# A change to a kernel

A Trainium2 kernel in Tile. Each change is traced through the code before it is run; then its result is given, and at the end why.

## The inputs

From the reference program:

~~~python
D_MODEL = 1024
BATCH = 1
SEQ = 512
DEPTH = 2
DEC_BATCH = 8
DEC_SEQ = 16
PAST_LEN = 256
CHUNK = 64
N_PREV_CHUNKS = 8
WINDOW = N_PREV_CHUNKS * CHUNK
BAND = (N_PREV_CHUNKS + 1) * CHUNK
N_HEADS = 8
HEAD_DIM = 64
ATTN_W = N_HEADS * HEAD_DIM
CONV_W = 512
CONV_K = 3
REL_CLIP = 128
N_REL = 2 * REL_CLIP + 1
D_FF = 2816
EPS = 1e-6
NEG_INF = -1e30
IN_COLS = 3 * CONV_W + 3 * ATTN_W + 2 * D_MODEL
kernel_name = "hybrid_shortconv_chunkband_macaron_step"
_drawn_inputs = setup_inputs
def setup_inputs(seed: int = 0) -> dict:
    key = jax.random.key(seed)
    ks = jax.random.split(key, 24)
    f32 = jnp.float32
    kv_rows = min(WINDOW, PAST_LEN)
    def nrm(k, shape, scale):
        return jax.random.normal(k, shape, f32) * scale
    def gain(k, shape):
        return 1.0 + 0.02 * jax.random.normal(k, shape, f32)
    return {
        "x_prompt": nrm(ks[0], (BATCH, SEQ, D_MODEL), 1.0),
        "x_sample": nrm(ks[1], (DEC_BATCH, DEC_SEQ, D_MODEL), 1.0),
        "cache_k": nrm(ks[2], (DEPTH, DEC_BATCH, kv_rows, N_HEADS, HEAD_DIM), 1.0),
        "cache_v": nrm(ks[3], (DEPTH, DEC_BATCH, kv_rows, N_HEADS, HEAD_DIM), 1.0),
        "state_conv": nrm(ks[4], (DEPTH, DEC_BATCH, CONV_K - 1, CONV_W), 1.0),
        "norm_ffn1": gain(ks[5], (DEPTH, D_MODEL)),
        "w_ffn1_gu": nrm(ks[6], (DEPTH, D_MODEL, 2 * D_FF), D_MODEL ** -0.5),
        "w_ffn1_down": nrm(ks[7], (DEPTH, D_FF, D_MODEL), D_FF ** -0.5),
        "norm_mix": gain(ks[8], (DEPTH, D_MODEL)),
        "w_in": nrm(ks[9], (DEPTH, D_MODEL, IN_COLS), D_MODEL ** -0.5),
        "b_gate": nrm(ks[10], (DEPTH, 2 * D_MODEL), 0.02),
        "w_conv": nrm(ks[11], (DEPTH, CONV_K, CONV_W), CONV_K ** -0.5),
        "rel_bias": nrm(ks[12], (DEPTH, N_HEADS, N_REL), 0.1),
        "w_conv_out": nrm(ks[13], (DEPTH, CONV_W, D_MODEL), CONV_W ** -0.5),
        "w_attn_out": nrm(ks[14], (DEPTH, ATTN_W, D_MODEL), ATTN_W ** -0.5),
        "w_o": nrm(ks[15], (DEPTH, D_MODEL, D_MODEL), D_MODEL ** -0.5),
        "norm_ffn2": gain(ks[16], (DEPTH, D_MODEL)),
        "w_ffn2_gu": nrm(ks[17], (DEPTH, D_MODEL, 2 * D_FF), D_MODEL ** -0.5),
        "w_ffn2_down": nrm(ks[18], (DEPTH, D_FF, D_MODEL), D_FF ** -0.5),
        "norm_final": gain(ks[19], (D_MODEL,)),
    }
def setup_inputs(seed=0):
    import zlib
    import numpy as np
    out = dict(_drawn_inputs(seed))
    spreads = {}
    factors = {'norm_ffn1': 3.304,
     'b_gate': 29.241,
     'rel_bias': 20.466,
     'norm_ffn2': 5.412,
     'norm_final': 8.049}
    for name, (base, spread) in spreads.items():
        noise = np.random.default_rng([zlib.crc32(name.encode()), seed]).standard_normal(out[name].shape)
        drawn = base * np.exp(spread * noise) if base else spread * noise
        out[name] = __import__('jax').numpy.asarray(drawn.astype(out[name].dtype))
    for name, factor in factors.items():
        out[name] = (out[name] * factor).astype(out[name].dtype)
    return out
~~~

## The kernel

This version passes the check below. Parts that the changes do not touch are left out, as marked.

~~~python
from contextlib import ExitStack
import numpy as np
import concourse.bass as bass
import concourse.tile as tile
from concourse import mybir
from concourse._compat import with_exitstack
from concourse.masks import make_identity
F32 = mybir.dt.float32
F32R = mybir.dt.float32r
AF = mybir.ActivationFunctionType
ALU = mybir.AluOpType
PSUM = bass.MemoryType.PSUM
P = 128
HP = P // 2
# ... lines 15 to 18 left out
TS = 16
T = SEQ + NB * TS
# ... lines 21 to 27 left out
KT = D // P
# ... lines 29 to 36 left out
USEG = 2 + TS
NP = KT // 2
# ... lines 39 to 59 left out
    at = 0
# ... lines 61 to 65 left out
    at, n = chunk_at(name, j)
    return n == 4 and at + n < FT
def ffn_order(name):
    chunks, plain = FFNS[name]
    out, held, j0 = [], [], 0
    for n in chunks:
        ms = list(range(KT)) if held else []
        step = max(2, -(-KT // n))
        for j in range(j0, j0 + n):
            out.append(("std" if j < plain else "gu", j))
            if ms and by_seven(name, held[0]):
                for _ in range((ROWS if n > 2 else (1, 1)).count(j - j0)):
                    out.append(("rows", (ms[:4], held)))
# ... lines 79 to 87 left out
def mixer_order():
    mix = lambda *rows: ("mix", rows)
# ... lines 90 to 93 left out
    out += gates[:2] + [("co", m) for m in range(4)] + gates[2:4] + [("rows", ("co", (4, 5, 6, 7)))]
    for i in range(2):
        out += [gates[4 + i], ("ao", 2 * i), ("ao", 2 * i + 1)]
    out += gates[6:] + [("rows", ("ao", (4, 5, 6, 7)))]
# ... lines 98 to 100 left out
def stages():
# ... lines 102 to 107 left out
    def ffn(name):
        held = 0
        for what, a in ffn_order(name):
# ... lines 111 to 119 left out
            elif what == "rows":
# ... lines 121 to 128 left out
    for l in range(L):
# ... lines 130 to 132 left out
        for what, _ in mixer_order():
            if what in ("mix", "rows"):
# ... lines 135 to 149 left out
def trunk(ctx: ExitStack, tc: tile.TileContext, xin, wst, small, pbias, samplebias, kcache, vcache, gfin,
          yout, yrows, ko, vo, co):
    nc = tc.nc
    PE, DVE, ACT, POOL, SP = nc.tensor, nc.vector, nc.scalar, nc.gpsimd, nc.sync
# ... lines 154 to 159 left out
    ps = ExitStack()
# ... lines 161 to 168 left out
    ORDERED = {mybir.EngineType.PE, mybir.EngineType.DVE, mybir.EngineType.Activation}
# ... lines 170 to 189 left out
    inner, at = set(), 0
# ... lines 191 to 199 left out
    sums, pool, spool = {}, [None], [None]
    lent, lean, at = {}, set(), 0
    for name, (_, units) in zip([f"{k}{l}" for l in range(L) for k in "amb"], stages()):
# ... lines 203 to 207 left out
        lean.update(ns[slice(*LEAN.get(name, (FREE, None)))])
    def lend(n):
        z = lent[n] = pool[0].tile([P, 2, HT], F32, tag="cap", name=f"lent{n}", bufs=6).rearrange(
            "p a b -> p (a b)")[:, h1]
        POOL.dma_start(z, wst[n][:, h1])
        POOL.dma_start(z, wst[n + 1][:, h1], accum_op=ALU.add)
    def lend_one(n):
        z = lent[n] = apart[0].tile([P, CH // 2], F32, tag="one", name=f"one{n}", bufs=2)
        POOL.dma_start(z, wst[n][:, h1])
        POOL.dma_start(z, wst[n + 1][:, h1], accum_op=ALU.add)
    def load(i):
        while len(raws) <= i:
# ... lines 220 to 225 left out
            SP.dma_start(raw, wst[n])
# ... lines 227 to 229 left out
    h1, h2 = slice(0, CH // 2), slice(CH // 2, CH)
    whole = slice(0, CH)
    sources = {}
    def source(i):
        if i >= len(slabs):
            return None
        if i not in sources:
            kind, n, arg = slabs[i]
            ra = load(n)
            if kind == "plain":
                sources[i] = [(ra, slice(0, arg))]
# ... lines 241 to 273 left out
                else:
                    sources[i] = [(rb, h2)]
        return sources[i]
    pending = []
    def prep(i):
        if i < len(ready) or i >= len(slabs):
            return
        assert i == len(ready)
        parts = source(i)
        hi = wp.tile([P, CH], F32R, tag="whi", name=f"whi{i}", bufs=3)
        lo = wp.tile([P, CH], F32R, tag="wlo", name=f"wlo{i}", bufs=3)
        ready.append((hi, lo))
        o = 0
        for src, c in parts:
            d = slice(o, o + c.stop - c.start)
            o = d.stop
            ACT.copy(hi[:, d], src[:, c])
            pending.append((lo[:, d], src[:, c], hi[:, d]))
    def flush():
        for lo, src, hi in pending:
            DVE.tensor_tensor(out=lo, in0=src, in1=hi.bitcast(F32), op=ALU.subtract)
        pending.clear()
    used = [0]
    def slab(hold=False):
        flush()
        i = used[0]
        used[0] += 1
        while len(ready) < min(i + 2, len(slabs)):
            prep(len(ready))
            flush()
        prep(i + 2)
        if not hold:
            flush()
        return ready[i], slabs[i]
    def ahead():
        source(len(ready))
    def begin():
        prep(used[0] + 2)
    def quiet():
        used[0] += 1
        return ready[used[0] - 1]
    def chunk():
        return slab()[0]
    hold = [False]
    class Tiles:
        def __init__(self):
            self.cur = None
            self.at = self.n = 0
        def take(self):
            if self.at == self.n:
                self.cur, (kind, _, width) = slab(hold[0])
                assert kind == "plain"
                self.at, self.n = 0, width // P
            j = self.at
            self.at += 1
            return tuple(c[:, j * P : (j + 1) * P] for c in self.cur)
    tiles = Tiles()
    def soon():
        return tc.high_priority(offset=300)
    def seed(ps, m, scale):
        ACT.activation(two(ps), halves(x[m]), AF.Copy, scale=scale)
    def multiply(ps, ws, xs, first, last, seeded=False):
        (wh, wl), (xh, xl) = ws, xs
        for j, (w, x) in enumerate(((wh, xh), (wh, xl), (wl, xh))):
            for a in range(2):
                PE.matmul(ps[:, a, :HT], w, x[a] if isinstance(x, tuple) else x[:, a * HT : (a + 1) * HT],
                          start=first and j == 0 and not seeded, stop=last and j == 2,
                          skip_group_check=seeded)
    def steps(ps, ops, at=(), seeded=False):
        n = len(ops)
        for k, (xh, xl) in enumerate(ops):
            if k in at:
                at[k]()
            multiply(ps, tiles.take(), (xh, xl), k == 0, k == n - 1, seeded)
            yield
    def product(ps, ops, at=(), seeded=False):
        for _ in steps(ps, ops, at, seeded):
            pass
    def block(ps, s, half, ops, ks, start, stop):
        for kp in ks:
            w = [z[:, (half * NP + kp) * P : (half * NP + kp + 1) * P] for z in s]
            xh, xl = ops(kp)
            for j, (a, b) in enumerate(((w[0], xh), (w[0], xl), (w[1], xh))):
                PE.matmul(ps, a, b, start=start and kp == 0 and j == 0,
                          stop=stop and kp == NP - 1 and j == 2, skip_group_check=True)
    sm = cp.tile([P, NSM], F32, name="sm")
    for c in (slice(O_G1, O_G1 + KT), slice(O_G1 + KT, NSM)):
        ACT.dma_start(sm[:, c], small[:, c])
    ident = cp.tile([P, P], F32, name="ident")
    make_identity(nc, ident)
    ones = cp.tile([P, 1], F32, name="ones")
    POOL.memset(ones, 1.0)
    fold = cp.tile([P, HP], F32, name="fold")
    POOL.tensor_tensor(out=fold, in0=ident[:, :HP], in1=ident[:, HP:], op=ALU.add)
    epst = cp.tile([P, 1], F32, name="epst")
    POOL.memset(epst, EPS)
    early = cp.tile([P, 1], F32, name="early")
    less, less1 = (cp.tile([P, n * KT], F32, name=f"less{n}") for n in (L, 1))
    for z, o in ((less, O_GM), (less1, O_G1)):
        POOL.tensor_scalar(out=z, in0=sm[:, o : o + z.shape[1]], scalar1=-1.0, scalar2=None, op0=ALU.mult)
    x = [xp.tile([P, T], F32, name=f"x{k}") for k in range(KT)]
    for k in range(KT):
        SP.dma_start(x[k], xin[:, k, :])
        if k == 0:
            raws.append(wp.tile([P, CH], F32, tag="raw", name="raw0", bufs=3))
        if k % 2 == 0:
            c = slice(k * P, (k + 2) * P)
            SP.dma_start(raws[0][:, c], wst[0][:, c])
    def norm(name, goff, ssum, keep):
        out = []
        for k in range(KT):
            g = sm[:, goff + k : goff + k + 1]
            hi = hp.tile([P, T], F32R, tag="hhi", name=f"hhi{name}_{k}")
            lo = hp.tile([P, T], F32R, tag="hlo", name=f"hlo{name}_{k}")
            ACT.activation(hi, x[k], AF.Copy, scale=g)
            DVE.scalar_tensor_tensor(out=lo, in0=x[k], scalar=g, in1=hi.bitcast(F32),
                                     op0=ALU.mult, op1=ALU.subtract)
            out.append((hi, lo))
        for k in range(KT):
            if k == 0:
                ACT.activation(ssum, x[k], AF.Square)
            else:
                sq = tmp(f"sq{name}_{k}")
                ACT.activation(sq, x[k], AF.Square)
                DVE.tensor_tensor(out=ssum, in0=ssum, in1=sq, op=ALU.add)
        st = Stats(name, False)
        st.caps, st.rr = (keep.tile([P, T], F32, name=f"{n}{name}") for n in ("caps", "rr"))
        def sums():
            st.sums([ssum], st.bank)
            st.roots()
            st.turn(ssum, st.r)
        def spread():
            st.spread([pr(f"nbc{name}_{a}")[:, :HT] for a in range(2)], ssum, st.rr)
        return out, st, (sums, spread)
    class Stats:
        def __init__(self, name, halved=True):
            self.name, self.halved = name, halved
            self.s = sp.tile([P, NT], F32, tag="nrms", name=f"nrms{name}", bufs=3)
            self.r = sp.tile([P, NT], F32, tag="ninv", name=f"ninv{name}", bufs=2)
        def sums(self, parts, ps):
            self.ps = ps
            for c in range(NT):
                self.column(ps[:, c : c + 1], parts, c)
        def column(self, out, parts, c, start=True, stop=True):
            for i, z in enumerate(parts):
                for o in range(0, P, 32):
                    t = c * P + o
                    if self.halved:
                        t = o // HP * z.shape[1] // 2 + c * HP + o % HP
                    PE.matmul(out[o : o + 32], z[:, t : t + 32], ones[:, 0:1],
                              start=start and i == 0, stop=stop and i == len(parts) - 1)
        def roots(self):
            ACT.activation(self.s, self.ps[:, :NT], AF.Sqrt, bias=epst[:, 0:1], scale=1.0 / D)
            DVE.reciprocal(self.r, self.s)
        def turn(self, out, r):
            n = out.shape[1] // P
            DVE.tensor_tensor(out=out[:, : n * HP].rearrange("p (c t) -> p c t", c=n),
                              in0=fold.unsqueeze(1).to_broadcast([P, n, HP]),
                              in1=r.unsqueeze(2).to_broadcast([P, n, HP]), op=ALU.mult)
        @staticmethod
        def rows(ps, turned):
            for i in range(2):
                q = slice(i * HP, (i + 1) * HP)
                PE.matmul(ps[i], ones[q].to_broadcast([HP, P]), turned[q, : ps[i].shape[1]], start=True, stop=True)
        def spread(self, ps, turned, out):
            self.rows(ps, turned)
            z = out.rearrange("p (i t) -> p i t" if self.halved else "p (c i t) -> p i c t", i=2,
                              **({} if self.halved else {"t": HP}))
            for i in range(2):
                ACT.copy(z[:, i], ps[i] if self.halved else ps[i].rearrange("p (c t) -> p c t", t=HP))
    def scaled(out, ps, rr):
        DVE.tensor_tensor(out=halves(out), in0=two(ps), in1=halves(rr), op=ALU.mult)
    class Expand(Stats):
# ... lines 447 to 454 left out
        def final(self, m, square=True, late=False):
# ... lines 456 to 470 left out
            B = E[:, 0:3:2] if not odd else halves(tmp(f"xb{n}")) if late else O[:, 3:5]
# ... lines 472 to 507 left out
        def plain(self, m):
# ... lines 509 to 523 left out
            c = slice(kp % 2 * HT, (kp % 2 + 1) * HT)
# ... lines 525 to 530 left out
        def mixed(self, kp):
            n = f"{self.name}_{kp}"
            hi, lo = self.ops[kp]
            (e1, e2), (o1, o2) = ([x[2 * kp + i][:, c] for c in (slice(0, HT), slice(HT, T))] for i in range(2))
# ... lines 535 to 586 left out
    def opening(fp, name, goff, n, pairs, tails):
# ... lines 588 to 592 left out
        for k in range(KT):
            h.append(ex.plain(k))
            c = slice(k * P, (k + 2) * P)
# ... lines 596 to 600 left out
        mixed = [z for kp in range(NP) for z in [ex.mixed(kp)] * 2]
        made = {2: (0, 1, 2), 3: (3,), 4: (4,), 5: (5, 6), 6: (7,)}
        us, gs, ps = [], [], []
# ... lines 604 to 624 left out
        at = {2: {4: begun}, 3: {1: lambda: ex.spread([att(f"nbc{name}_{a}")[:, :HT] for a in range(2)])}}
# ... lines 626 to 664 left out
    def seven(n, bank, X, c1, u2, c5, first, second, third, last):
        def new(i):
            return bank(f"m{i}{n}")[:, :HT]
        def mul(ps, s, half, x, start):
            for ks in (range(NP // 2), range(NP // 2, NP)):
# ... lines 670 to 702 left out
    def gate_up(fp, n, ex, first, tails, put, j, pair, later, at, halve):
# ... lines 704 to 710 left out
        every, most, end = range(NP), range(NP - 1), range(NP - 1, NP)
        g, u = tmp(f"g{n}"), tmp(f"u{n}")
        t1, t2 = slice(0, HT), slice(HT, T)
        both = cap("c1_")
# ... lines 715 to 835 left out
    class Pair:
# ... lines 837 to 839 left out
        def product(self, n, u, g, hi, lo, held=None):
            if self.E is None:
# ... lines 842 to 844 left out
                at, kinds = slice(0, 2), (X11, XT5)
            else:
                z = self.O = self.fp.tile([P, 5, HT], F32, name=f"do{n}", tag="odd", bufs=1)
                DVE.tensor_tensor(out=z[:, 3:5], in0=halves(u), in1=halves(g), op=ALU.mult)
                at, kinds = slice(3, 5), (X21, X22)
# ... lines 850 to 870 left out
        def odd(self, u):
            A, B = self.A, self.B
# ... lines 873 to 891 left out
        def keep(self, kinds, hi, lo):
            for i, kind in enumerate(kinds):
                c = slice(i * HT, (i + 1) * HT)
# ... lines 895 to 920 left out
    def down_rows(fp, n, ms, pairs, tails, later):
        A, B = (acc(f"d{i}{n}") for i in "ab")
        a, b = ([z[:, u, :HT] for u in range(2)] for z in (A, B))
        c = [att(f"dc{n}_{u}")[:, :HT] for u in range(2)]
        t1, t2 = slice(0, HT), slice(HT, T)
        second = ms[0] > 0
        def mul(ps, s, half, kind, start):
            for u in range(2):
                for i, pair in enumerate(pairs):
                    kp = half * NP + 2 * u + i
                    wh, wl = (z[:, kp * P : (kp + 1) * P] for z in s)
                    xh, xl = pair.X[kind]
                    for j, (w, y) in enumerate(((wh, xh), (wh, xl), (wl, xh))):
                        PE.matmul(ps[u], w, y, start=start and i == 0 and j == 0,
                                  stop=i == 1 and j == 2, skip_group_check=True)
# ... lines 936 to 941 left out
        def stage(name, ps, scale=0.5):
# ... lines 943 to 949 left out
        def send(z, r, cols):
            for u in range(2):
                POOL.dma_start(x[ms[2 * u + r]][:, cols], z[:, u], accum_op=ALU.add)
        def take(ps, r, cols, scale=0.5):
# ... lines 954 to 993 left out
    def ffn(name, fp, ex, goff, after, end=False):
# ... lines 995 to 1029 left out
        mode = ExitStack()
# ... lines 1031 to 1039 left out
        for what, a in ffn_order(name):
            if what == "gu" and a == free:
                order({mybir.EngineType.PE})
# ... lines 1043 to 1046 left out
            if what == "gu":
                pair = None
                if by_seven(name, a):
                    i, odd = divmod(a - chunk_at(name, a)[0], 2)
                    if not odd:
                        at = chunk_at(name, a)[0]
                        rows = at and by_seven(name, at - 1)
                        pairs[a] = Pair(fp, f"{name}_{a}", i, later, TURNS[i if rows else i + 2])
# ... lines 1055 to 1061 left out
            if what == "rows":
# ... lines 1063 to 1105 left out
    def mixer(l, after):
        with tc.tile_pool(name=f"yp{l}", bufs=1, reuse_waits="tile") as yp, \
# ... lines 1108 to 1115 left out
            t1, t2 = slice(0, HT), slice(HT, T)
# ... lines 1117 to 1122 left out
            with tc.tile_pool(name=f"mp{l}", bufs=2, reuse_waits="tile") as mp:
# ... lines 1124 to 1151 left out
                def others():
# ... lines 1153 to 1163 left out
                    POOL.dma_start(co[l], cn)
                    yield from gate_pair(0)
                with tc.manual_schedule(engines={mybir.EngineType.PE}):
# ... lines 1167 to 1192 left out
    class Operands:
        def __init__(self, l, pool, h, first, second):
            self.l, self.h = l, h
            self.ts = [tuple(pool.tile([P, 3, HT], F32R, name=f"t{i}{l}_{kp}") for i in ("hi", "lo"))
                       for kp in range(NP)]
            self.a = [halves(z) for z in first]
            self.b = [halves(second[kp % len(second)]) for kp in range(NP)]
            t1, t2 = slice(0, HT), slice(HT, T)
# ... lines 1201 to 1227 left out
    def outputs(l, gp, X, st, cs, ycp, yas, sigmoid, gates):
        rr, t1, t2 = st.rr, slice(0, HT), slice(HT, T)
# ... lines 1230 to 1237 left out
        every = range(NP)
# ... lines 1239 to 1367 left out
        def rows(name, ms, first, mid=None, late=None, end=False, defer=False):
            n = f"{name}{l}_{ms[0]}"
            gs = [gates[m + (KT if name == "ao" else 0)] for m in ms]
            B, A = (acc(f"r{i}{n}") for i in "ba")
# ... lines 1372 to 1374 left out
            def mul(ps, s, half, k, start):
                for u in range(2):
                    for i in range(2):
                        kp = half * NP + 2 * u + i
                        wh, wl = (z[:, kp * P : (kp + 1) * P] for z in s)
                        xh, xl = kind(name, i, k)
                        for j, (w, x_) in enumerate(((wh, xh), (wh, xl), (wl, xh))):
                            PE.matmul(ps[u], w, x_, start=start and i == 0 and j == 0,
                                      stop=i == 1 and j == 2, skip_group_check=True)
# ... lines 1384 to 1460 left out
        rows("co", (4, 5, 6, 7), None)
# ... lines 1462 to 1471 left out
        rows("ao", (4, 5, 6, 7), None, lambda: given(1, 3), None, True)
# ... lines 1473 to 1478 left out
    def attention(l, h, norms, stats, ops, mp, yas, ycp, both, others):
# ... lines 1480 to 1482 left out
        NQ = SEQ // P
        KS = PAST + TS
        bd = mp.tile([P, NB, npair, 2 * TS], F32, name=f"bd{l}", bufs=1)
        POOL.memset(bd, 0.0)
        ks = mp.tile([P, npair, NB * TS], F32, name=f"ks{l}", bufs=1)
        qa, ka = {}, {}
        def qk(p):
            q = qa[p] = mp.tile([P, T], F32, name=f"q{l}_{p}", tag="q")
            k = ka[p] = mp.tile([P, T], F32, name=f"k{l}_{p}", tag="k")
            def queries():
                DVE.scalar_tensor_tensor(out=q, in0=q, scalar=HD ** -0.5, in1=rr, op0=ALU.mult, op1=ALU.mult)
                for e in range(2):
                    r = slice(e * HD, (e + 1) * HD)
                    POOL.tensor_copy(bd[r, :, p, e * TS : (e + 1) * TS],
                                     q[r, SEQ:].rearrange("p (b t) -> p b t", b=NB))
            def keys():
                POOL.dma_start(ko[l, :, p, :], k)
                POOL.tensor_copy(ks[:, p, :], k[:, SEQ:])
# ... lines 1501 to 1509 left out
        norms.bank = pr(f"nps{l}")
        pv = [att(f"pv{l}_{i}") for i in range(nt - 1)] + [pr(f"pv{l}_{nt - 1}")]
        for c in range(KT // 2):
            wh, wl = chunk()
            for kk in range(2):
# ... lines 1515 to 1517 left out
                for t in range(nt):
                    for j, (w, xx) in enumerate(((wh, xh), (wh, xl), (wl, xh))):
                        PE.matmul(pv[t], xx[:, t * P : (t + 1) * P],
# ... lines 1521 to 1524 left out
        for t in (nt - 1, *range(nt - 1)):
            ACT.activation(vs[t], pv[t], AF.Copy, scale=rc[:, t : t + 1])
            POOL.dma_start(vo[l, t], vs[t])
        vnew = vs[NQ]
        for make, kp in ((ops.early, 0), (ops.early, 1), (ops.early, 2), (ops.late, 0), (ops.early, 3),
                         (ops.late, 1), (ops.late, 2), (ops.late, 3)):
            make(kp)
        for i, _ in enumerate(qk(0)):
            if i == 3:
                for kp in range(NP):
# ... lines 1535 to 1538 left out
        def scores(p):
            heads = [2 * p + e for e in range(2)]
            bias, ss, st = [], [], []
            for hh in heads:
                n = f"{l}_{hh}"
                bias.append(mp.tile([P, SEQ], F32, name=f"bias{n}", tag="bias"))
                POOL.dma_start(bias[-1], pbias[l, hh])
                POOL.memset(bias[-1][0:CHUNK, SEQ - CHUNK :], NEG)
# ... lines 1547 to 1549 left out
            for rows in ((3,), (1,), (0, 2)):
                pss = [(pr if rows == (1,) else att)(f"pss{l}_{hh}_{rows[0]}") for hh in heads]
                spans, o = [], 0
                for i in rows:
                    spans.append((i, slice(o, o + (i + 1) * P)))
                    o = spans[-1][1].stop
                for i, c in spans:
                    for e in range(2):
                        r = slice(e * HD, (e + 1) * HD)
                        PE.matmul(pss[e][:, c], qa[p][r, i * P : (i + 1) * P], ka[p][r, : (i + 1) * P],
# ... lines 1560 to 1578 left out
        at = {j: sum(width[i] for i in order[:n]) for n, j in enumerate(order)}
        turned = {}
        def turn(p, first=None):
            if p not in turned:
                turned[p] = [mp.tile([P, offs[-1] + SEQ], F32, name=f"pt{l}_{2 * p + e}", tag="pt")
                             for e in range(2)]
            pt = turned[p]
            def blocks(ps, e, js):
                s = weights[2 * p + e]
                n = 0
                for j in js:
                    for i in range(j, NQ):
                        PE.transpose(ps[:, n : n + P], s[:, offs[i] + j * P : offs[i] + (j + 1) * P], ident)
                        n += P
            def take(copy, e, js, ps):
                n = sum(width[j] for j in js)
                with soon():
                    copy(pt[e][:, at[js[0]] : at[js[0]] + n], ps[:, :n])
            parts = ((0,), (DVE.tensor_copy,) * 2), ((1, 3), (DVE.tensor_copy, ACT.copy))
            if first is not None:
                parts = (((3, 2), (DVE.tensor_copy, ACT.copy)),) if first else (
                    parts[0], ((1,), (ACT.copy, DVE.tensor_copy)))
            for js, copies in parts:
                for e in range(2):
                    ps = (pr if first and not e else att)(f"ptp{l}_{2 * p + e}_{js[0]}")
                    blocks(ps, e, js)
                    take(copies[e], e, js, ps)
            if first is not None:
                return
            ps = pr(f"ptp{l}_{2 * p}_2")
            for e in range(2):
                blocks(ps[:, e * width[2] :], e, (2,))
            for e in range(2):
                take(DVE.tensor_copy, e, (2,), ps[:, e * width[2] :])
        def values(p):
            pt = turned.pop(p)
            py = att(f"py{l}_{p}")
            for j in range(NQ):
                for e in range(2):
                    hh = 2 * p + e
                    PE.matmul(py[e * HD : (e + 1) * HD, j * P :], vs[j][:, hh * HD : (hh + 1) * HD],
                              pt[e][:, at[j] : at[j] + width[j]], start=j == 0, stop=j == NQ - 1)
            with soon():
                ACT.copy(yas[:, p, 0:SEQ], py)
        fill(2)
        scores(0)
        fill(15)
        scores(1)
        fill(4)
        turn(0, 0)
        fill(2)
        turn(0, 1)
        fill(2)
        values(0)
        fill(6)
        scores(2)
        for p in range(1, npair):
            if p + 1 < npair:
                fill(6)
                turn(p)
                fill(8 if p + 2 < npair else 11)
                values(p)
                if p + 2 < npair:
                    scores(p + 2)
            else:
                turn(p)
                fill(6)
                values(p)
        sbias = mp.tile([P, KS], F32, name=f"sbias{l}", bufs=1)
        POOL.dma_start(sbias, samplebias[l])
        G = 2
        held = {}
        def sscores(b):
            n = f"{l}_{b}"
            kcs = []
            for e, tag in enumerate("qk"):
                kc = mp.tile([P, T], F32, name=f"kc{n}_{e}", tag=tag)
                kcs.append(kc[:, : npair // 2 * KS].rearrange("p (a k) -> p a k", k=KS))
                SP.dma_start(kcs[e][:, :, :PAST], kcache[l, b, :, e * npair // 2 : (e + 1) * npair // 2])
            vraw = mp.tile([P, offs[-1] + SEQ], F32, name=f"vc{n}", tag="s")
            vraw = vraw[:, : 2 * AW].rearrange("p (a k) -> p a k", a=2)
            SP.dma_start(vraw, vcache[l, b])
            rows = slice(b * TS, (b + 1) * TS)
            vn = mp.tile([P, SEQ], F32, name=f"vn{n}", tag="bias")[:, :AW]
            POOL.memset(vn, 0.0)
            SP.dma_start(vn[:TS], vnew[rows])
            for e, kc in enumerate(kcs):
                POOL.tensor_copy(kc[:, :, PAST:], ks[:, e * npair // 2 : (e + 1) * npair // 2, rows])
            pss = att(f"spss{n}")[:, :KS]
            for p in range(npair):
                PE.matmul(pss[32 * p : 32 * p + 32], bd[:, b, p, :], kcs[2 * p // npair][:, p % (npair // 2), :],
                          start=True, stop=True)
            box = mp.tile([P, offs[-1] + SEQ], F32, name=f"ss{n}", tag="pt")
            s = box[:, :KS]
            POOL.memset(box[:, KS + 2 * P : KS + 3 * P], 0.0)
            st = mp.tile([P, 2, NQ], F32, name=f"sst{n}", tag="st", bufs=4)
            with soon():
                DVE.tensor_tensor_reduce(out=s, in0=pss, in1=sbias, scale=1.0, scalar=NEG,
                                         op0=ALU.add, op1=ALU.max, accum_out=st[:, 0, 0:1])
                softmax(s, st, [(0, KS)])
            held[b] = box, st, vraw, vn
        def weights_of(n, box):
            s = box[:, :KS]
            pt = box[:, KS : KS + 2 * P].rearrange("p (a b) -> p a b", a=2)
            pn = box[:, KS + 2 * P : KS + 3 * P]
            ptp = att(f"sptp{n}")
            for j in range(2):
                PE.transpose(ptp[:, j * P : (j + 1) * P], s[:, j * P : (j + 1) * P], ident)
            PE.transpose(ptp[:TS, 2 * P : 3 * P], s[:, PAST:], ident)
            with soon():
                ACT.copy(pt, ptp[:, : 2 * P].rearrange("p (a b) -> p a b", a=2))
                DVE.tensor_copy(pn[:TS], ptp[:TS, 2 * P : 3 * P])
        def svalues(n, box, st, vraw, vn):
            pt = box[:, KS : KS + 2 * P].rearrange("p (a b) -> p a b", a=2)
            pn = box[:, KS + 2 * P : KS + 3 * P]
            yx = mp.tile([P, P], F32, name=f"yx{n}", tag="yx")
            pys = att(f"spy{n}")[:, :P]
            for j, (w, v) in enumerate(((pn, vn), (pt[:, 0], vraw[:, 0]), (pt[:, 1], vraw[:, 1]))):
                for p in range(npair):
                    r = slice(32 * p, 32 * p + 32)
                    PE.matmul(pys[r], w[:, r], v[:, p * P : (p + 1) * P], start=j == 0, stop=j == 2)
            with soon():
                ACT.activation(yx, pys, AF.Copy, scale=st[:, 1, 0:1])
            return yx
        def give(group, yxs):
            ptx = att(f"ptx{l}_{group[0]}")
            for i, yx in enumerate(yxs):
                PE.transpose(ptx[:, i * P : (i + 1) * P], yx, ident)
            c0, c1 = SEQ + group[0] * TS, SEQ + (group[-1] + 1) * TS
            for e in range(2):
                r = slice(e * HD, (e + 1) * HD)
                with soon():
                    (ACT.copy if e else DVE.tensor_copy)(
                        yas[r, :, c0:c1].rearrange("p a (b t) -> p a b t", b=G),
                        ptx[r, : G * P].rearrange("p (b a e t) -> p a b e t", b=G, a=npair, e=2)[:, :, :, e, :])
        for b in range(G):
            sscores(b)
        for b in range(0, NB + G, G):
            fill(9 if b < NB else 5)
            if b:
                give(done, yxs)
            if b == NB:
                break
            done = range(b, b + G)
            for c in done:
                weights_of(f"{l}_{c}", held[c][0])
            fill(7)
            yxs = [svalues(f"{l}_{c}", *held.pop(c)) for c in done]
            if b + G < NB:
                for c in done:
                    sscores(c + G)
        fill(KT * KT)
    def softmax(s, st, parts):
        n = len(parts)
        with soon():
            DVE.tensor_scalar(out=st[:, 0, :n], in0=st[:, 0, :n], scalar1=-1.0, scalar2=None, op0=ALU.mult)
        for i, (o, w) in enumerate(parts):
            ACT.activation(s[:, o : o + w], s[:, o : o + w], AF.Exp, bias=st[:, 0, i : i + 1],
                           accum_out=st[:, 1, i : i + 1])
        with soon():
            DVE.reciprocal(st[:, 1, :n], st[:, 1, :n])
    def conv(l, c, pair, upper, c5, rr2, cn, y):
        n = f"{l}_{c}"
        t1, t2 = slice(0, HT), slice(HT, T)
        ct = tmp(f"ct{n}")
        u = tp.tile([P, UW], F32, name=f"u{n}", tag="t")
        samp = lambda z: z[:, SEQ:].rearrange("p (b t) -> p b t", b=NB)
        us = u[:, 2 + SEQ :].rearrange("p (b t) -> p b t", b=NB)
        first, half = upper(ct)
# ... lines 1748 to 1754 left out
        POOL.memset(u[:, 0:2], 0.0)
        o = O_ST + (l * CT + c) * NB * 2
        POOL.tensor_copy(us[:, :, 0:2], sm[:, o : o + NB * 2].rearrange("p (b t) -> p b t", b=NB))
        yield from pair(f"cv{c}", first, lambda pa: add(y[:, t2], pa, c5), third,
                        lambda pa: minus(u[:, 2 : 2 + HT], pa, ct[:, t1]))
        POOL.tensor_copy(cn[:, c, 0:2], u[:, SEQ : SEQ + 2])
        POOL.tensor_copy(cn[:, c, 2:].rearrange("p (b t) -> p b t", b=NB), us[:, :, TS:])
        wc = [sm[:, O_WC + (l * 3 + j) * CT + c :][:, 0:1] for j in range(3)]
        ACT.activation(y[:, :SEQ], u[:, 0:SEQ], AF.Copy, scale=wc[0])
        ACT.activation(samp(y), us[:, :, 0:TS], AF.Copy, scale=wc[0])
        for j in (1, 2):
            DVE.scalar_tensor_tensor(out=y[:, :SEQ], in0=u[:, j : j + SEQ], scalar=wc[j],
                                     in1=y[:, :SEQ], op0=ALU.mult, op1=ALU.add)
            DVE.scalar_tensor_tensor(out=samp(y), in0=us[:, :, j : j + TS], scalar=wc[j],
                                     in1=samp(y), op0=ALU.mult, op1=ALU.add)
    class Final:
# ... lines 1771 to 1775 left out
        def all(self, ops):
# ... lines 1777 to 1780 left out
            SP.dma_start(self.g, gfin)
            rr = pool[0].tile([P, T], F32, tag="cap", name="frr", bufs=6)[:, :FEAT]
            st, nb = self.st, FEAT // P
            self.rows = [[pr(f"prow{i}{h}") for h in range(2)] for i in range(2)]
# ... lines 1785 to 1806 left out
            self.rows.append([att(f"prow2{h}") for h in range(2)])
# ... lines 1808 to 1835 left out
        def product(self, m, ops, ws):
            self.pd = att(f"pdf{m}")[:, :FEAT]
            for k, ((xh, xl), (wh, wl)) in enumerate(zip(ops, ws)):
                for j, (w, z) in enumerate(((wh, xh), (wh, xl), (wl, xh))):
                    PE.matmul(self.pd, w[:, m * P : (m + 1) * P], z[:, :FEAT], start=k == 0 and j == 0,
# ... lines 1841 to 1848 left out
        def turned(self, i):
            c = slice(FEAT + i * P, FEAT + (i + 1) * P)
            for m in range(KT):
                h, o = divmod(m, KT // 2)
                PE.matmul(self.rows[i][h][:, o * P : (o + 1) * P], x[m][:, c], ident, is_transpose=True,
                          start=o == 0, stop=False, skip_group_check=True)
        def half(self, i, h, ops, ws):
            tokens = slice(FEAT + i * P, FEAT + (i + 1) * P)
            c = slice(h * D // 2, (h + 1) * D // 2)
            for k, ((xh, xl), (wh, wl)) in enumerate(zip(ops, ws)):
                for j, (z, w) in enumerate(((xh, wh), (xl, wh), (xh, wl))):
                    PE.matmul(self.rows[i][h], z[:, tokens], w[:, c], start=False,
                              stop=k == len(ops) - 1 and j == 2, skip_group_check=True)
        def column(self, i, o):
            return self.root[:, 3 * i + o :][:, 0:1]
        def square(self, i, h):
            ACT.activation(tmp(f"sqr{i}{h}")[:, : D // 2], self.rows[i][h], AF.Square,
# ... lines 1866 to 1873 left out
        def ahead(self, i):
            c = slice(0, D // 2)
            DVE.tensor_tensor(out=self.y[i][:, c], in0=self.rows[i][0], in1=self.g[:, c], op=ALU.mult)
        def scaled(self, i, h, n=1):
            w = D // 2 // n
            for o in range(n):
                c = slice(h * D // 2 + o * w, h * D // 2 + (o + 1) * w)
                DVE.scalar_tensor_tensor(out=self.y[i][:, c], in0=self.rows[i][h][:, o * w : (o + 1) * w],
                                         scalar=self.column(i, 2), in1=self.g[:, c],
                                         op0=ALU.mult, op1=ALU.mult)
                SP.dma_start(yrows[i][:, c], self.y[i][:, c])
        def rest(self, i, n=1):
            w = D // 2 // n
            for o in range(n):
                c = slice(o * w, (o + 1) * w)
                ACT.activation(self.y[i][:, c], self.y[i][:, c], AF.Copy, scale=self.column(i, 2))
                (ACT if o == n - 1 and i else SP).dma_start(yrows[i][:, c], self.y[i][:, c])
        def out(self, k, rr):
# ... lines 1892 to 1894 left out
            SP.dma_start(yout[:, k], z)
# ... lines 1896 to 1919 left out
def _stream(i):
# ... lines 1921 to 1927 left out
    for l in range(L):
        def ffn(name, gu, down):
# ... lines 1930 to 1932 left out
            for what, a in ffn_order(name):
# ... lines 1934 to 1943 left out
                elif what == "rows":
# ... lines 1945 to 1958 left out
        rows = {"q": q, "k": k, "B": _cols(B), "C": _cols(C), "V": _cols(V), "g": _cols(g),
                "co": _cols(i["w_conv_out"][l]), "ao": _cols(i["w_attn_out"][l]), "o": _cols(i["w_o"][l])}
        held = []
        for what, m in mixer_order():
            if what == "v":
                out.append(v.reshape(KT // 2, 2, P, AW).transpose(0, 2, 1, 3).reshape(-1, P, CH))
            elif what == "mix":
                out.append(chunks(held))
                held = []
                out.append(chunks([rows[name][a][o::2] for name, a in m for o in range(2)]))
            elif what == "rows":
# ... lines 1970 to 1972 left out
                out.append(chunks([rows[name][a][o::2] for r in range(2) for o in range(2)
                                   for a in ms[2 * r : 2 * r + 2]]))
            else:
                held.append(rows[what][m])
# ... lines 1977 to 1979 left out
def _layout(inputs):
    i = {n: np.asarray(a) for n, a in inputs.items()}
    tok = np.concatenate([i["x_prompt"].reshape(SEQ, D), i["x_sample"].reshape(NB * TS, D)])
# ... lines 1983 to 1991 left out
    q = np.arange(TS)[:, None]
    sbias = i["rel_bias"][:, :, np.clip(q + PAST - np.arange(PAST + TS), -CLIP, CLIP) + CLIP]
    sbias = sbias.reshape(L, P, PAST + TS)
# ... lines 1995 to 2005 left out
def kernel(**inputs):
# ... lines 2007 to 2025 left out
    return (
        c(tok[:SEQ]).reshape(1, SEQ, D),
        c(tok[SEQ:]).reshape(NB, TS, D),
# ... lines 2029 to 2031 left out
        c(kk[:, SEQ:]).reshape(L, NB, TS, H, HD),
        c(vv[:, SEQ:]).reshape(L, NB, TS, H, HD),
        c(cc[:, 1:]),
    )
~~~

## The check

Each version is built for the chip and then run in the instruction-level simulator with its race detector on. The run must end, and the outputs must be finite and agree with the reference within bounds. A version can fail by a data race, a semaphore race, a deadlock, NaN or inf, wrong values, a read of memory that it has not written, or a refusal by the build. The simulator fills memory that was never written with NaN and refuses most reads of bytes that still belong to an earlier tile. Tile gives a tile its slot at its first write; tiles of one tag take their slots in the order in which the code first writes them, while other ready work may be reordered; a deadlock over slots is found when the kernel is built.

## Change 1, to the kernel above

~~~diff
--- before.py
+++ after.py
@@ -354,8 +354,9 @@
             w = [z[:, (half * NP + kp) * P : (half * NP + kp + 1) * P] for z in s]
             xh, xl = ops(kp)
             for j, (a, b) in enumerate(((w[0], xh), (w[0], xl), (w[1], xh))):
-                PE.matmul(ps, a, b, start=start and kp == 0 and j == 0,
-                          stop=stop and kp == NP - 1 and j == 2, skip_group_check=True)
+                for c in (slice(0, HP), slice(HP, P)):
+                    PE.matmul(ps, a[c], b[c], start=start and kp == 0 and j == 0 and c.start == 0,
+                              stop=stop and kp == NP - 1 and j == 2, skip_group_check=True)
     sm = cp.tile([P, NSM], F32, name="sm")
     for c in (slice(O_G1, O_G1 + KT), slice(O_G1 + KT, NSM)):
         ACT.dma_start(sm[:, c], small[:, c])
~~~

### Trace

1. The diff has one hunk, in `block`. The single `PE.matmul(ps, a, b, ...)` of each product becomes a loop over `c in (slice(0, HP), slice(HP, P))`, issuing matmuls on `a[c]` and `b[c]`. `start` gains `and c.start == 0`; `stop` keeps its old expression. It touches SBUF weights `s`, operands from `ops(kp)`, and one PSUM destination `ps`. No tag, pool or allocation changes.

2. Shapes. `P = 128` and `HP = P // 2 = 64`. `w[0]` and `w[1]` are 128-column slices of `[P, CH]` tiles, so `a[c]` is `[64, 128]`. `b[c]` has 64 partitions, and both operands start at partition 0 or at 64. `T = 512 + 8*16 = 640`; with `HT` used as half of T, a moving width is 320, under the 512 limit. F32R dtypes are unchanged. Is a contraction of 64 legal at those starts? The printed `scores` already slices `qa[p][r, ...]` and `ka[p][r, ...]` with `HD = 64` in the same way, and the Trainium skill's page on TensorE permits row positions at multiples of 32. The operands agree on their start partition, so the instruction form holds.

3. Arithmetic. Are any contraction rows dropped or doubled? Rows 0..63 and rows 64..127 partition 0..127 exactly once, so each pair sums to the former K=128 product. With NP = 4 and `ks = range(4)`, the instruction count rises from 12 to 24. First trip, kp=0, j=0: c=0 may have start, c=64 has none. A middle trip, kp=2, j=1: neither half starts or stops. Last trip, kp=3, j=2: both halves carry stop.

4. Could the start flag lose a half? If the first half's flag clears the bank's written bits and writes, the second half finds them set on its own 320 columns and all four quadrants, and adds. A start on the second half would have overwritten the first; `c.start == 0` prevents that. The double stop has no accumulation effect, and `skip_group_check=True` remains. In issue order the values are right.

5. Initialisation. Does any half read rows nobody wrote? `prep` writes full-partition `whi` through `ACT.copy(hi[:, d], src[:, c])`, and `flush` writes `wlo` over the same partitions. The old matmul read all 128 rows of both operands, and the new pair reads the same union. No new bytes are read.

6. Placement in the array. The c=0 matmul has K=64 starting at partition 0, hence the row tile at row 0. The c=64 matmul has K=64 starting at partition 64, hence the row tile at row 64. Formerly every matmul covered all row groups. Both halves have M=128, so both write PSUM partitions 0..127, the same four quadrants, and the same `ps` columns in one bank.

7. What orders the two PSUM writes? The new loop issues them back to back, with no operation on another engine between them. Tile's dependency handling supplies queue order only for two TensorE instructions. It excepts different row tiles writing one bank, and asks for a separate PSUM tile per row tile. Here `ps` is one tile, so that separation is absent. No wait is printed between the halves.

8. Does program order on the PE suffice? The Trainium skill's page on TensorE says matmuls in distinct row groups run concurrently, about 4 ns apart at start. Completion in program order does not keep their streams apart: with widths near 320 columns, the streams overlap. The Trainium skill's PSUM page says that TensorE writes from different row tiles of one tiling mode into one bank and quadrant raise `PSUM_COLLISION`, or give silently wrong sums at tiny widths. The overlap recurs for every j and every kp, and also between one pair's c=64 and the next pair's c=0.

9. Do the printed half-row matmuls elsewhere share a bank in this way? `rows` in `Stats` writes `ps[i]` with i tied to `q`; its printed callers form separate `pr` or `att` tiles. `scores` writes `pss[e]` with e tied to `r`, again separate tiles. Both forms therefore give each row half its own destination, unlike the changed loop. The `32 * p` outputs in `sscores` use a full contraction and differ by column tile, another case.

10. The callers of `block` lie in omitted lines, so the exact tile and the first trip cannot be named. Each call with a non-empty `ks` nevertheless produces the conflicting pair on its own `ps`. Shape, coverage, initialisation and the start flag close. The fault met first is the unordered pair of PSUM writes from two row tiles into one bank, present on every schedule; any wrong sums would follow from it. The forecast is a PSUM bank conflict reported as a data race.

Verdict before the run: it fails with a data race (chance of passing: 12 in 100).

### Result

The version failed with a data race.

~~~text
PsumBankConflict: PSUM bank conflict (core 0): PE WRITE(paa0_4_785) and the earlier PE WRITE(paa0_4_785) both use PSUM bank 6, partitions 0-31, and nothing orders them: the earlier instruction is PE instruction #407 and engine PE is only synchronized with PE instructions through #310. PSUM collision: two Tensor Engine matmuls from different row tiles (stationary operands at SBUF partitions 0 and 64, tiling mode 64x128) write the same PSUM bank quadrant (partitions 0-127 and 0-127) without ordering. The PE array runs different row tiles of one tiling mode concurrently; on trn2 this is NRT error 1004 (PSUM_COLLISION) at 4 or more fp32 columns per matmul and silently wrong sums at 1-2 columns.
Prior Instruction I-792 :  PE Matmult wait:S[Activation_49]>=56 out=[dt.float32@paa0_4_785_set:[[512, 128], [1, 320]]] in=[dt.float32r@xhia0_0_131_set+1600:[[2240, 64], [1, 320]], dt.float32r@whi8_637_set:[[1024, 64], [1, 128]]] start_tensor_calc=True stop_tensor_calc=False tile_size=(64, 128) tile_position=(0, 0) 
Current Instruction I-793 :  PE Matmult out=[dt.float32@paa0_4_785_set:[[512, 128], [1, 320]]] in=[dt.float32r@xhia0_0_131_set+144960:[[2240, 64], [1, 320]], dt.float32r@whi8_637_set+65536:[[1024, 64], [1, 128]]] start_tensor_calc=False stop_tensor_calc=False tile_size=(64, 128) tile_position=(64, 0) 
  F
~~~

## Why change 1 failed

Another version passed the same check. Against the failing version:

~~~diff
--- before.py
+++ after.py
@@ -354,9 +354,8 @@
             w = [z[:, (half * NP + kp) * P : (half * NP + kp + 1) * P] for z in s]
             xh, xl = ops(kp)
             for j, (a, b) in enumerate(((w[0], xh), (w[0], xl), (w[1], xh))):
-                for c in (slice(0, HP), slice(HP, P)):
-                    PE.matmul(ps, a[c], b[c], start=start and kp == 0 and j == 0 and c.start == 0,
-                              stop=stop and kp == NP - 1 and j == 2, skip_group_check=True)
+                PE.matmul(ps, a, b, start=start and kp == 0 and j == 0,
+                          stop=stop and kp == NP - 1 and j == 2, skip_group_check=True)
     sm = cp.tile([P, NSM], F32, name="sm")
     for c in (slice(O_G1, O_G1 + KT), slice(O_G1 + KT, NSM)):
         ACT.dma_start(sm[:, c], small[:, c])
@@ -1662,7 +1661,7 @@
             rows = slice(b * TS, (b + 1) * TS)
             vn = mp.tile([P, SEQ], F32, name=f"vn{n}", tag="bias")[:, :AW]
             POOL.memset(vn, 0.0)
-            SP.dma_start(vn[:TS], vnew[rows])
+            POOL.dma_start(vn[:TS], vnew[rows])
             for e, kc in enumerate(kcs):
                 POOL.tensor_copy(kc[:, :, PAST:], ks[:, e * npair // 2 : (e + 1) * npair // 2, rows])
             pss = att(f"spss{n}")[:, :KS]
~~~

In `block`, each 128-row contraction is split into `a[c], b[c]` with `c` covering partitions 0-63 and 64-127, and both halves go to the same `ps`. The message shows the consequence. I-792 runs at tile position (0, 0) and I-793 at (64, 0), both in tiling mode 64x128, and both write 320 columns of bank 6 on partitions 0-127. I-792 has `start_tensor_calc=True` and I-793 has it False, so this is the first pair of an accumulation. I-793 carries no wait, and PE is synchronized with its own instructions only through #310, while the earlier write is #407.

The deciding rule is in the message and the Trainium skill's PSUM page: matmuls from different row tiles of one tiling mode run concurrently and may not write one bank quadrant unordered.

The first hunk of the passing version restores the single `PE.matmul(ps, a, b, ...)`; the second only moves the `vn[:TS]` load from `SP` to `POOL` and touches no matmul. Every product then spans all 128 contraction rows, so no half-row tiles remain in `block`. That cures the conflict and does not merely silence the check. On a chip the harm is real: at 320 columns both sources give error 1004. This kernel on a chip was not run.

The trace in hindsight. Steps 6 to 8 decided it: two row tiles, one `ps`, queue order only, concurrent streams. The message confirms the 64-row operands, the 320 columns, the common partitions 0-127 and the missing order. Recounted, four `kp` times three products give 12 matmuls before and 24 after, as step 3 says. Step 10 could not name the caller, since the calls of `block` are left out; the result names the tile as `paa0_4_785`, in bank 6, at the first pair, but not the calling line. Step 2's doubt over legality is settled for the build, which accepted the half-row matmuls with their tile positions. Step 4's sums in issue order were not run to a comparison.

To carry over. When one matmul is split along its contraction into partition ranges that start at 0 and 64, check whether the pieces accumulate into the same PSUM bank and quadrants. Program order on the Tensor Engine and correct start flags do not order different row tiles of one tiling mode that write one bank quadrant.
